# A change to a kernel

A Trainium2 kernel in raw Bass. Each change is traced through the code before it is run; then its result is given, and at the end why.

## The inputs

From the reference program:

~~~python
D_MODEL = 1024
BATCH = 1
SEQ = 1024
DEPTH = 1
CHUNK = 64
Q_BLOCK = 128
EPS = 1e-6
NEG_INF = -1e30
MLA_HEADS = 4
MLA_NOPE = 128
MLA_ROPE = 64
MLA_V = 128
Q_LORA = 256
KV_LORA = 128
ROPE_THETA = 10000.0
RWKV_HEADS = 8
RWKV_HD = 64
RWKV_W = RWKV_HEADS * RWKV_HD
DECAY_LORA = 64
AAA_LORA = 64
GATE_LORA = 128
LNX_EPS = 64e-5
MLA_OUT = MLA_HEADS * MLA_V
MIX_W = MLA_OUT + RWKV_W
MLA_IN = Q_LORA + KV_LORA + MLA_ROPE
RWKV_IN = 3 * RWKV_W + DECAY_LORA + AAA_LORA + GATE_LORA
IN_COLS = MLA_IN + RWKV_IN
MEM_TOKENS = 256
XA_HEADS = 4
XA_HD = D_MODEL // XA_HEADS
PEER_HEADS = 8
N_KEYS = 128
N_EXPERTS = N_KEYS * N_KEYS
PEER_TOPK = 16
PEER_QDIM = 256
PEER_HALF = PEER_QDIM // 2
TOKEN_BLOCK = 128
kernel_name = "hybrid_mla_rwkv7_peer_block"
~~~

The reference program's inputs, by name, type and shape:

~~~text
x: float32 [1, 1024, 1024]
mem: float32 [1, 256, 1024]
positions: int32 [1, 1024]
norm_mix_g: float32 [1, 1024]
w_in: float32 [1, 1024, 2240]
shift_mu: float32 [1, 1792]
q_norm_g: float32 [1, 256]
kv_norm_g: float32 [1, 128]
w_uq: float32 [1, 256, 768]
w_ukv: float32 [1, 128, 1024]
rw_w0: float32 [1, 512]
rw_w_up: float32 [1, 64, 512]
rw_a0: float32 [1, 512]
rw_a_up: float32 [1, 64, 512]
rw_g_up: float32 [1, 128, 512]
rw_k_k: float32 [1, 512]
rw_k_a: float32 [1, 512]
rw_r_k: float32 [1, 8, 64]
rw_lnx_w: float32 [1, 512]
rw_lnx_b: float32 [1, 512]
w_out: float32 [1, 1024, 1024]
norm_xa_g: float32 [1, 1024]
norm_mem_g: float32 [1, 1024]
xa_wq: float32 [1, 1024, 1024]
xa_wk: float32 [1, 1024, 1024]
xa_wv: float32 [1, 1024, 1024]
xa_wo: float32 [1, 1024, 1024]
norm_ffn_g: float32 [1, 1024]
peer_wq: float32 [1, 1024, 2048]
peer_keys: float32 [1, 8, 2, 128, 128]
expert_u: float32 [1, 16384, 1024]
expert_v: float32 [1, 16384, 1024]
final_norm_g: float32 [1024]
~~~

## The kernel

This version passes the check below. Parts that the changes do not touch are left out, as marked.

~~~python
from contextlib import ExitStack
import concourse.bass as bass
import numpy as np
from concourse import mybir
F32 = mybir.dt.float32
F32R = mybir.dt.float32r
I32 = mybir.dt.int32
U32 = mybir.dt.uint32
ALU = mybir.AluOpType
ACT = mybir.ActivationFunctionType
AX = mybir.AxisListType
P = 128
D = 1024
T = 1024
KC = D // P
NT = T // P
# ... lines 17 to 19 left out
ROPE = 64
# ... lines 21 to 28 left out
PH = 8
NK = 128
TOPK = 16
# ... lines 32 to 55 left out
    def sem(self, name):
        self.sems.append(self.nc.alloc_semaphore(f"{self.name}_{name}"))
        return self.sems[-1]
# ... lines 59 to 72 left out
def reduce_angle(nc, dve, out, turns, ang, quarter):
    nc.vector.tensor_scalar(out[:, :], ang[:, :], float(1.0 / TWO_PI), 0.25 * quarter, ALU.mult, ALU.add)
    dve.drain()
    nc.vector.tensor_scalar(turns[:, :], out[:, :], ROUNDER, -ROUNDER, ALU.add, ALU.add)
    dve.drain()
    nc.vector.scalar_tensor_tensor(out=out[:, :], in0=turns[:, :], scalar=-TWO_PI_A, in1=ang[:, :],
                                   op0=ALU.mult, op1=ALU.add)
    dve.drain()
    for part in (TWO_PI_B, TWO_PI_C):
        nc.vector.scalar_tensor_tensor(out=out[:, :], in0=turns[:, :], scalar=-part, in1=out[:, :],
# ... lines 83 to 88 left out
def build_constants(nc, consts, cols_d, x_d, xT, x_sums, weights, first_raw, positions, ang, sin):
    with Stage(nc, "const") as st:
        loaded, made = st.sem("loaded"), st.sem("made")
        pos_i, arg, turns = st.sb("pos_i", [ROPE, T], I32), st.sb("arg", [ROPE, T]), st.sb("turns", [ROPE, T])
# ... lines 93 to 125 left out
        def _(dve):
# ... lines 127 to 132 left out
            reduce_angle(nc, dve, arg, turns, ang, 0).then_inc(angle_ready, 1)
# ... lines 134 to 204 left out
    def __init__(self, nc, st, consts, src, gain=None, rstd=None, summed=None):
# ... lines 206 to 259 left out
    def __init__(self, nc, st, weights, n_tiles, x, first_raw, following, unroll=False):
# ... lines 261 to 282 left out
    def loads(self, sp, store=None):
# ... lines 284 to 312 left out
    def highs(self, act, after=None):
# ... lines 314 to 339 left out
    def products(self, pe, after=None):
# ... lines 341 to 421 left out
def mla_prepare_stage(nc, consts, feats, feats_d, ang, cos, sin, krope, wq, wkv, w_q, w_kv):
    with Stage(nc, "mprep") as st:
# ... lines 424 to 426 left out
        arg, turns, krot, kr = (st.sb(x, [ROPE, T]) for x in ("arg", "turns", "krot", "kr"))
# ... lines 428 to 476 left out
        def _(dve):
            reduce_angle(nc, dve, arg, turns, ang, 1).then_inc(angle_ready, 1)
# ... lines 479 to 497 left out
def mla_stage(nc, consts, feats, cos, sin, krope, mix, wq, wkv, w_q, w_kv, gates_d):
# ... lines 499 to 502 left out
    before = [sum(groups[:i]) for i in range(NT + 1)]
# ... lines 504 to 711 left out
        def sem(name, n):
            per_tile[name] = (st.sem(name), n)
            return name
# ... lines 715 to 1366 left out
def cross_attention_stage(nc, consts, qo, k, v):
    hd = D // XH
    scale = float(hd ** -0.5)
    with Stage(nc, "xa") as st:
# ... lines 1371 to 1399 left out
        def _(pe):
# ... lines 1401 to 1423 left out
                    pe.wait_ge(po_taken, h * 4 + (2 * s + a + 1))
                    for m in range(2):
                        last = nc.tensor.matmul(po[a][:, :], vh[:, m, a * P:(a + 1) * P], prT[:, m, :],
                                                start=(m == 0), stop=(m == 1))
                    last.then_inc(po_full, 1)
            def head(h, more):
                scores(h, 1)
                values(h, 0)
                if more:
                    scores(h + 1, 0)
                values(h, 1)
            scores(0, 0)
            each_head(pe, head)
        @block.scalar
        def _(act):
            def exps(h, s):
                act.wait_ge(max_ready, h * 2 + (s + 1))
                for i in range(4):
                    last = nc.scalar.activation(pr[s][:, i, :], x[s][:, i * MEM:(i + 1) * MEM], ACT.Exp,
                                                bias=mx[:, s, i:i + 1], scale=scale, accum_out=rsum[:, s, i:i + 1])
                last.then_inc(exp_done, 1)
            def transposed(h, s):
                for m in range(2):
                    act.wait_ge(pt_full, h * 4 + (2 * s + m + 1))
                    act.wait_ge(po_taken, h * 4 + (2 * s + 2))
                    nc.scalar.activation(prT[:, m, :], pt[m][:, :, :].rearrange("p a b -> p (a b)"),
                                         ACT.Copy).then_inc(pt_taken, 1)
            def head(h, more):
                transposed(h, 0)
                exps(h, 1)
                transposed(h, 1)
                if more:
                    exps(h + 1, 0)
            act.nop().then_inc(exp_done, 2)
            act.nop().then_inc(pt_taken, 2)
            exps(0, 0)
            each_head(act, head)
        @block.vector
        def _(dve):
            def maxima(h, s):
                dve.drain()
                dve.wait_ge(s_full, h * 2 + (s + 1))
                nc.vector.tensor_reduce(mx[:, s, :], x[s][:, :].rearrange("p (i m) -> p i m", m=MEM), AX.X, ALU.max)
                dve.drain()
                nc.vector.tensor_scalar(mx[:, s, :], mx[:, s, :], -scale, None, ALU.mult).then_inc(max_ready, 1)
            def normalize(h, s):
                dve.wait_ge(exp_done, h * 2 + (s + 3))
                nc.vector.reciprocal(rsum[:, s, :], rsum[:, s, :])
                dve.drain()
                nc.vector.tensor_tensor(pr[s][:, :, :], pr[s][:, :, :],
                                        rsum[:, s, :].unsqueeze(2).broadcast_to([P, 4, MEM]),
                                        ALU.mult).then_inc(probs_ready, 1)
            def outputs(h, s):
                for a in range(2):
                    dve.wait_ge(po_full, h * 4 + (2 * s + a + 1))
                    nc.vector.tensor_copy(qo[:, at(h * 2 + a), s * HALF:(s + 1) * HALF].rearrange(
                        "p a t -> p (a t)"), po[a][:, :]).then_inc(po_taken, 1)
            def head(h, more):
                normalize(h, 0)
                maxima(h, 1)
                outputs(h, 0)
                normalize(h, 1)
                if more:
                    maxima(h + 1, 0)
                outputs(h, 1)
            dve.nop().then_inc(po_taken, 2)
            maxima(0, 0)
            each_head(dve, head)
DENSE = NT - 2
PASSES = ((0, 1, 2), (3, 4, 5))
EARLY_SLOTS, PASS_SLOTS = 148, 28
RING_IN, RING_OUT = 8, 6
TD = DENSE * P
HD = TD // 2
UNITS = NT * PH
PIECES = 6
SPARSE = NT - DENSE
SLOTS = SPARSE * PH * TOPK
GROUP = 2
HOME_ROWS = 4
# ... lines 1504 to 1509 stand in the diff
            + [(head, tile) for head in range(PH) for tile in PASSES[1] + (looked_up if head >= 5 else ())])
def unit_pieces():
    at, slot = {}, FIRST_UNIT
    for n in range(UNITS):
        if slot < WT - 1:
            steps = ((0, 1, 2, 3, 4), (5, 6))
        elif slot < WT + NK:
            steps = ((0,), (1, 2, 3), (4,), (5, 6))
        else:
            steps = ((0,), (1,), (2,), (3,), (4,), (5, 6))
        for i, pieces in enumerate(steps):
            at.setdefault(slot + i, []).extend((n, piece) for piece in pieces)
        slot += len(steps) - 1
        if slot == WT - 1:
            slot = WT + 2
    return at
def peer_stage(nc, consts, h, high, low, rstd, first_raw, w_query, keys_d, expert_u, expert_uv, fin_row, scores_d, hidden_d, gates_d, h_d,
               out, low_home, high_home):
    LOW = -3.0e38
    RING = 3
    units = unit_order()
    pieces_at = unit_pieces()
    looked_up = [n for n, (head, tile) in enumerate(units) if tile >= DENSE]
    OUT = WT + NK
    with Stage(nc, "peer") as st:
        rest, late_rows, late_in = low_home["rest"], high_home["rows"], high_home["in"]
        raw = [first_raw] + [st.sb(f"raw{i}", [P, KC * P]) for i in (1, 2)]
        uh = [st.sb(f"uh{i}", [P, KC * P], F32R) for i in range(2)]
        ul = [st.sb(f"ul{i}", [P, KC * P], F32R) for i in range(2)]
        hid = [st.sb(f"hid{i}", [P, T]) for i in range(2)]
        ps = [st.psum(f"ps{i}", [P, 2, HALF]) for i in range(4)]
        sc, scw = [st.sb(f"sc{i}", [P, 2, NK]) for i in range(2)], st.sb("scw", [P, 2, NK])
        work = st.sb("work", [P, 4 * TOPK * TOPK])
        cand = work[:, 0:TOPK * TOPK].rearrange("p (a b) -> p a b", b=TOPK)
        candw = work[:, TOPK * TOPK:2 * TOPK * TOPK]
        sel = work[:, 2 * TOPK * TOPK:4 * TOPK * TOPK].rearrange("p (w a b) -> p w a b", w=2, b=TOPK)
        idx, gates = st.sb("idx", [P, UNITS, TOPK], U32), st.sb("gates", [P, UNITS, TOPK])
        identr = st.sb("identr", [P, P], F32R)
        pre = st.sb("pre", [P, SLOTS])
        with ExitStack() as home:
            keys = home.enter_context(nc.sbuf_tensor("peer_keys", [P, WT, NK], F32))
            sq = home.enter_context(nc.sbuf_tensor("peer_sq", [P, T], F32))
        xrow = [st.sb(f"xrow{i}", [P, D]) for i in range(SPARSE)]
        acc = [st.sb(f"acc{i}", [P, D]) for i in range(SPARSE)]
        with ExitStack() as home:
            q = [home.enter_context(nc.sbuf_tensor(f"peer_q{i}", [P, T], F32)) for i in range(2)]
            s = [home.enter_context(nc.sbuf_tensor(f"peer_s{i}", [P, NT, NK], F32)) for i in range(2)]
        with ExitStack() as home:
            early_rows = low_home["rows"] + [home.enter_context(nc.sbuf_tensor(f"peer_rows{i}", [P, 2 * D], F32))
                                             for i in range(HOME_ROWS, RING_IN)]
            prior_e, prior_g = (home.enter_context(nc.sbuf_tensor(f"peer_{x}", [P, DENSE, WRITTEN - 1, TOPK], F32))
                                for x in ("prior_e", "prior_g"))
        val = raw
        act_in = [st.sb(f"act_in{i}", [P, HALF]) for i in range(2)] + [hid[0][:, 0:HALF]]
        gat = [st.sb(f"gat{i}", [P, HALF]) for i in range(2)] + [hid[0][:, HALF:T]]
        vh = [st.sb(f"vh{i}", [P, D], F32R) for i in range(2)] + [uh[0]]
        vl = [st.sb(f"vl{i}", [P, D], F32R) for i in range(2)] + [ul[0]]
        ah, al = ([st.sb(f"{x}{i}", [P, HALF], F32R) for i in range(RING)] for x in ("ah", "al"))
        vals, ix, ixf = st.sb("vals", [P, 2, TOPK]), st.sb("ix", [P, 2, TOPK], U32), st.sb("ixf", [P, 2, TOPK])
        place, placef = st.sb("place", [P, 2, TOPK], U32), st.sb("placef", [P, 2, TOPK])
        e12, flat_e = st.sb("e12", [P, 2, TOPK]), st.sb("flat_e", [P, TOPK])
        cv, ci, gexp = st.sb("cv", [P, TOPK]), st.sb("ci", [P, TOPK], U32), st.sb("gexp", [P, TOPK])
        iota_i, iota = st.sb("iota_i", [P, TOPK], I32), st.sb("iota", [P, TOPK])
        sums, std = st.sb("sums", [P, NT]), st.sb("std", [P, NT])
        tok_i, tok = st.sb("tok_i", [P, NT], I32), st.sb("tok", [P, NT])
        nmax, gsum = st.sb("nmax", [P, 1]), st.sb("gsum", [P, 1])
        w_stored, w_taken, s_mm, s_ready, keys_ready = [st.sem(f"w_stored{i}") for i in range(2)], st.sem("w_taken"), st.sem(
            "s_mm"), st.sem("s_ready"), st.sem("keys_ready")
        sq_ready, sq_summed, std_ready, rstd_ready = (st.sem(x) for x in (
            "sq_ready", "sq_summed", "std_ready", "rstd_ready"))
# ... lines 1580 to 1586 stand in the diff
        u_high, u_low, mm_done, gelu_done = (st.sem(x) for x in ("u_high", "u_low", "mm_done", "gelu_done"))
        v_high, product, a_high, split_done, block_done = (st.sem(x) for x in (
            "v_high", "product", "a_high", "split_done", "block_done"))
        sums_full, half_out, other_out, squared, rooted, inverted, scaled_out, out_stored = (st.sem(x) for x in (
            "sums_full", "half_out", "other_out", "squared", "rooted", "inverted", "scaled_out", "out_stored"))
        sc_used, cv_ready, gate_exp, idx_ready, iota_ready = (st.sem(x) for x in (
            "sc_used", "cv_ready", "gate_exp", "idx_ready", "iota_ready"))
        gain_ready, rows_full, rows_taken, pre_done, gel_done, row_used = (st.sem(x) for x in (
            "gain_ready", "rows_full", "rows_taken", "pre_done", "gel_done", "row_used"))
        row_squared, row_rooted, row_inverted, row_done = (st.sem(x) for x in (
            "row_squared", "row_rooted", "row_inverted", "row_done"))
        block = st.block()
        gates_flat = gates_d.rearrange("j i t -> (j i t)").unsqueeze(1)
        done = [x[:, a * D:a * D + D] for x in late_in for a in range(2)]
        gain = rstd
        by_head = scores_d.rearrange("(h t) p w k -> h p w t k", h=PH)
        ss = ps[3][:, :, :].rearrange("p a (t k) -> p (a t) k", k=NK)
        def pair(i):
            return ps[i][:, :, :].rearrange("p a t -> p (a t)")
        def halves_of(i):
            return ps[i][:, :, 0:HD]
        def pieces_of(slot):
            return pieces_at.get(slot, [])
        def row_place(p):
            i, k = divmod(p, TOPK)
            return i % SPARSE, looked_up[i], k
        def ahead(b):
            return {OUT - 2: 0, OUT - 1: 1}.get(b)
# ... lines 1615 to 1622 stand in the diff
            g -= EARLY_SLOTS // GROUP
            return OUT + 13 + (g * 17) // 2 if g < PASS_SLOTS // GROUP else OUT + NK + 3 + 3 * (g - PASS_SLOTS // GROUP)
        groups = SLOTS // GROUP
        groups_at = {group_slot(g): g for g in range(groups)}
        gelu_at = {group_slot(g) + 1: g for g in range(groups)}
        sums_at = {group_slot(g) + 1: g for g in range(groups)}
        assert len(groups_at) == len(gelu_at) == len(sums_at) == groups
        row_end = max(sums_at) + 1
        def rows(p):
            if p < EARLY_SLOTS:
                return early_rows[p % RING_IN], early_ready[p % RING_IN], p // RING_IN + 1
            i = p - EARLY_SLOTS
            return late_rows[i % RING_OUT], late_ready[i % RING_OUT], i // RING_OUT + 1
        dense = [n for n, (head, tile) in enumerate(units) if tile < DENSE]
        def rows_by(i, k):
            if i < 7:
                return 0
            if i < 33:
                return min(EARLY_SLOTS, EARLY_SLOTS * ((i - 7) * TOPK + k + 1) // (26 * TOPK))
            return EARLY_SLOTS + (min(PASS_SLOTS, PASS_SLOTS * ((i - 34) * TOPK + k + 1) // (13 * TOPK)) if i > 33 else 0)
        @block.sync
        def _(sp):
            def load_scores(n):
                if n >= 2:
                    sp.wait_ge(sc_used, n - 1)
                head, tile = units[n]
                for i in range(2):
                    sp.wait_ge(w_stored[i], 16 * (head + 1))
                sp.dma_start(sc[n % 2][:, :, :], scores_d[head * NT + tile]).then_inc(sc_ready[n % 2], 16)
            def load_raw(b):
                if b >= 3:
                    sp.wait_ge(u_low, b - 2)
                sp.dma_start(raw[b % 3][:, :], w_query[b] if b < WT else expert_u[b - WT]).then_inc(raw_ready[b % 3], 16)
            def store_scores(j):
                sp.wait_ge(s_ready, j + 1)
                sp.dma_start(by_head[j // 2, :, j % 2], s[j % 2][:, :, :]).then_inc(w_stored[j % 2], 16)
            def load_out(q):
                p, c = divmod(q, NK)
                r, tiles = q % 3, PASSES[p]
                tokens, n = slice(tiles[0] * P, tiles[-1] * P + P), len(tiles) * P
                if q == 0:
                    sp.wait_ge(row_used, EARLY_SLOTS)
                if q < 3:
                    sp.wait_ge(u_low, OUT + q - 2)
                else:
                    sp.wait_ge(split_done, q - 2)
                if q == 2:
                    sp.wait_ge(stored[0], 16 * (NK // 2))
                sp.dma_start(val[r][:, :], expert_uv[c * P:(c + 1) * P, D:2 * D]).then_inc(in_ready[r], 16)
                if p == 0:
# ... lines 1673 to 1680 stand in the diff
                sp.wait_ge(h_stored, 16)
                sp.dma_start(rest[p][:, :, 0:len(tiles) * P],
                             h_d[:, :, tiles[0] * P:tiles[-1] * P + P].rearrange("k p t -> p k t")
                             ).then_inc(rest_ready[p], 16)
            def next_scores(slot):
                for n, piece in pieces_of(slot):
                    if piece == 4 and n + 2 < UNITS:
                        load_scores(n + 2)
            sp.nop().then_inc(raw_ready[0], 16)
            load_raw(1)
            sp.dma_start(keys[:, :, :], keys_d).then_inc(keys_ready, 16)
            load_raw(2)
            sp.dma_start(h_d.rearrange("k p t -> p k t"), h[:, :, :]).then_inc(h_stored, 16)
            for b in range(WT):
                load_raw(b + 3)
                if b >= 2:
                    store_scores(b - 2)
                if b == FIRST_UNIT:
                    load_scores(0)
                    load_scores(1)
                next_scores(b)
            for c in range(NK):
                if c < 2:
                    store_scores(WT - 2 + c)
                next_scores(WT + c)
                if c + 3 < NK:
                    load_raw(WT + c + 3)
                sp.wait_ge(gelu_done, c + 5)
                sp.dma_start(hidden_d[c][:, 0:TD], hid[c % 2][:, 0:TD]).then_inc(stored[c % 2], 16)
                if c >= NK - 4 and c < NK - 1:
                    load_out(c - (NK - 4))
            next_scores(OUT)
            sp.wait_ge(x_low, 2 * KC)
            sp.dma_start(gain[:, :], fin_row.broadcast_to([P, D])).then_inc(gain_ready, 16)
            for q in range(2, 2 * NK):
                if q > 2:
                    load_out(q)
                next_scores(OUT + q - 1)
                if q in (24, NK - 48):
                    load_rest(0 if q == 24 else 1)
                if q == NK + 8:
                    for i, tile in enumerate(PASSES[0]):
                        sp.wait_ge(scaled_out, i + 1)
                        sp.dma_start(out[tile * P:(tile + 1) * P, :], done[i][:, :]).then_inc(out_stored, 16)
            for i in range(SPARSE):
                sp.wait_ge(row_done, i + 1)
                sp.dma_start(out[TD + i * P:TD + i * P + P, :], acc[i][:, :]).then_inc(out_stored, 16)
            for i, tile in enumerate(PASSES[1]):
                sp.wait_ge(scaled_out, len(PASSES[0]) + i + 1)
                sp.dma_start(out[tile * P:(tile + 1) * P, :], done[i][:, :]).then_inc(out_stored, 16)
            sp.wait_ge(out_stored, 16 * NT)
            for i in range(2):
                sp.wait_ge(stored[i], 16 * (NK // 2))
        @block.gpsimd
        def _(pool):
            def look_up(p):
                n, k = row_place(p)[1:]
                buffer, ready, use = rows(p)
                pool.wait_ge(idx_ready, n + 1)
                if p == 0:
                    pool.wait_ge(h_stored, 16)
                    pool.wait_ge(rows_full, 2 * SPARSE)
                    pool.wait_ge(scaled, KC)
                    pool.wait_ge(s_mm, WT)
                    for i in range(2):
                        pool.wait_ge(w_stored[i], 16 * PH)
                if p < EARLY_SLOTS and p >= RING_IN:
                    pool.wait_ge(row_used, p - RING_IN + 1)
                if p == EARLY_SLOTS:
                    pool.wait_ge(mm_done, WT + NK)
                if p >= EARLY_SLOTS + RING_OUT:
                    pool.wait_ge(row_used, p - RING_OUT + 1)
                pool.indirect_dma_start(buffer[:, :], None, expert_uv,
                                        bass.IndirectOffsetOnAxis(ap=idx[:, n, k:k + 1], axis=0)).then_inc(ready, 16)
            nc.gpsimd.iota(iota_i[:, :], [[1, TOPK]], base=0, channel_multiplier=0).then_inc(iota_ready, 1)
            nc.gpsimd.iota(tok_i[:, :], [[P, NT]], base=0, channel_multiplier=1).then_inc(iota_ready, 1)
            turn = 0
# ... lines 1758 to 1777 stand in the diff
                for kc in range(KC):
                    if first:
                        pe.wait_ge(x_low, KC + kc + 1)
                    cols = slice(kc * P, kc * P + P)
                    for w, x in ((uh[i % 2], high), (uh[i % 2], low), (ul[i % 2], high)):
                        for a in range(2):
                            last = nc.tensor.matmul(ps[i][:, a, 0:HD], w[:, cols], x[:, kc, a * HD:(a + 1) * HD],
                                                    start=(kc == 0 and w is uh[i % 2] and x is high),
                                                    stop=(kc == KC - 1 and w is ul[i % 2]))
                last.then_inc(mm_done, 1)
            def product(b):
                i = b % 2
                for kc in range(KC):
                    if b == 0:
                        pe.wait_ge(x_low, kc + 1)
                    cols = slice(kc * P, kc * P + P)
                    for w, x in ((uh[i], high), (uh[i], low), (ul[i], high)):
                        for a in range(2):
                            last = nc.tensor.matmul(ps[i][:, a, :], w[:, cols], x[:, kc, a * HALF:(a + 1) * HALF],
                                                    start=(kc == 0 and w is uh[i] and x is high),
                                                    stop=(kc == KC - 1 and w is ul[i]))
                    if b == 1 and kc == 1:
                        sum_squares()
                last.then_inc(mm_done, 1)
            def sum_squares():
                pe.wait_ge(sq_ready, 1)
                for a in range(2):
                    part = slice(a * HALF, (a + 1) * HALF)
                    nc.tensor.matmul(ps[2][:, a, :], consts["ones"][:, :], rstd[:, part], start=True, stop=False)
                    last = nc.tensor.matmul(ps[2][:, a, :], consts["ones"][:, :], sq[:, part], start=False, stop=True)
                last.then_inc(sq_summed, 1)
            def scores(j):
                if j == 0:
                    pe.wait_ge(keys_ready, 16)
                pe.wait_ge(w_taken, j + 1)
                if j:
                    pe.wait_ge(s_ready, j)
                for t in range(NT):
                    last = nc.tensor.matmul(ss[:, t, :], q[j % 2][:, t * P:(t + 1) * P], keys[:, j, :],
                                            start=True, stop=True)
                last.then_inc(s_mm, 1)
            def token_rows(i):
                t = slice(TD + i * P, TD + i * P + P)
                if i:
                    pe.wait_ge(rows_taken, 2 * i)
                else:
                    pe.wait_ge(s_ready, WT)
                for f in range(KC):
                    for x in (high, low):
                        last = nc.tensor.matmul(ps[3][:, f // 4, (f % 4) * P:(f % 4 + 1) * P], x[:, f, t],
                                                identr[:, :], start=(f % 4 == 0 and x is high),
                                                stop=(f % 4 == 3 and x is low), skip_group_check=True)
                last.then_inc(rows_full, 1)
                for f in range(KC):
                    last = nc.tensor.matmul(ps[2][:, f // 4, (f % 4) * P:(f % 4 + 1) * P], h[:, f, t],
                                            consts["ident"][:, :], start=(f % 4 == 0), stop=(f % 4 == 3),
                                            skip_group_check=True)
                last.then_inc(rows_full, 1)
            for b in range(WT):
                pe.wait_ge(u_low, b + 1)
                if b >= 2:
                    pe.wait_ge(w_taken, b - 1)
                product(b)
                if b:
                    scores(b - 1)
            scores(WT - 1)
            for i in range(4):
                pe.wait_ge(u_low, WT + i + 1)
                if i == 2:
                    pe.wait_ge(rows_taken, 2 * SPARSE)
                block_in(i, i == 0)
                if i < SPARSE:
                    token_rows(i)
            with pe.Fori(1, NK // 4) as g:
                for i in range(4):
                    pe.wait_ge(u_low, g * 4 + (WT + i + 1))
                    pe.wait_ge(gelu_done, g * 4 + (i + 1))
                    block_in(i)
            def block_out(p, r, first_block=False, last_block=False):
                for i, tile in enumerate(PASSES[p]):
                    n = p * len(PASSES[0]) + i
# ... lines 1859 to 1897 left out
        def taken(eng, q):
            p, c = divmod(q, NK)
            if c == NK - 1:
                eng.wait_ge(sums_full, len(PASSES[0]) + p * len(PASSES[1]))
# ... lines 1902 to 1904 left out
        def _(act):
# ... lines 1906 to 1943 left out
            def highs_out(q):
                act.wait_ge(in_ready[q % 3], 48 * (q // 3 + 1))
                n = len(PASSES[q // NK]) * P
# ... lines 1947 to 1953 left out
            def halves():
                for i in range(len(PASSES[0])):
                    act.wait_ge(sums_full, i + 1)
                    nc.scalar.activation(done[i][:, 0:HALF], ps[i % 4][:, 0, :], ACT.Copy).then_inc(half_out, 1)
            def squares(p):
                first = p * len(PASSES[0])
                for i in range(len(PASSES[p])):
# ... lines 1961 to 1969 left out
                act.wait_ge(squared, first + len(PASSES[p]))
                part = slice(first, first + len(PASSES[p]))
                nc.scalar.activation(std[:, part], sums[:, part], ACT.Sqrt, bias=consts["eps"][:, 0:1],
                                     scale=1.0 / D).then_inc(rooted, 1)
            def row_squares():
                act.wait_ge(row_used, SLOTS)
                for i in range(SPARSE):
                    if i:
                        act.wait_ge(row_squared, i)
                    nc.scalar.activation(ul[1][:, :], acc[i][:, :], ACT.Square,
                                         accum_out=sums[:, DENSE + i:DENSE + i + 1]).then_inc(row_squared, 1)
                act.wait_ge(row_squared, SPARSE)
                nc.scalar.activation(std[:, DENSE:NT], sums[:, DENSE:NT], ACT.Sqrt, bias=consts["eps"][:, 0:1],
# ... lines 1983 to 2029 left out
        def _(dve):
# ... lines 2031 to 2055 left out
            def choose(n, piece):
# ... lines 2057 to 2073 left out
                if piece == 2:
                    for w in range(2):
                        nc.vector.max_index(ix[:, w, 8:16], vals[:, w, 8:16], scw[:, w, :])
                    nc.vector.tensor_tensor(cand[:, :, :], vals[:, 0, :].unsqueeze(2).broadcast_to([P, TOPK, TOPK]),
                                            vals[:, 1, :].unsqueeze(1).broadcast_to([P, TOPK, TOPK]), ALU.add)
# ... lines 2079 to 2087 left out
                if piece == 4:
                    nc.vector.max_index(ci[:, 8:16], cv[:, 8:16], candw[:, :])
                    dve.drain()
                    nc.vector.tensor_scalar(place[:, 0, :], ci[:, :], 4, None, ALU.logical_shift_right)
                    nc.vector.tensor_scalar(place[:, 1, :], ci[:, :], 15, None, ALU.bitwise_and)
                    dve.drain()
                    nc.vector.tensor_copy(placef[:, :, :], place[:, :, :])
                    dve.drain()
                    nc.vector.tensor_tensor(sel[:, :, :, :],
                                            placef[:, :, :].unsqueeze(3).broadcast_to([P, 2, TOPK, TOPK]),
                                            iota[:, :].unsqueeze(1).unsqueeze(1).broadcast_to([P, 2, TOPK, TOPK]),
                                            ALU.is_equal)
                if piece == 5:
                    nc.vector.tensor_tensor(sel[:, :, :, :], sel[:, :, :, :],
                                            ixf[:, :, :].unsqueeze(2).broadcast_to([P, 2, TOPK, TOPK]), ALU.mult)
# ... lines 2103 to 2107 left out
                    head, tile = units[n]
                    kept = tile < DENSE and head < WRITTEN - 1
                    e = prior_e[:, tile, head, :] if kept else flat_e[:, :]
# ... lines 2111 to 2114 left out
                    if kept:
                        last = nc.vector.tensor_copy(prior_g[:, tile, head, :], gates[:, n, :])
                    if tile >= DENSE:
# ... lines 2118 to 2123 left out
                if piece == 6 and earlier_heads(n):
                    head, tile = units[n]
                    m = head * TOPK
                    e = prior_e[:, tile, head, :] if head < WRITTEN - 1 else flat_e[:, :]
                    same = work[:, 0:TOPK * m].rearrange("p (k j) -> p k j", j=m)
                    nc.vector.tensor_tensor(same, e.unsqueeze(2).broadcast_to([P, TOPK, m]),
                                            prior_e[:, tile, 0:head, :].rearrange("p h k -> p (h k)").unsqueeze(1)
                                            .broadcast_to([P, TOPK, m]), ALU.is_equal)
                    dve.drain()
                    nc.vector.tensor_tensor(same, same,
                                            prior_g[:, tile, 0:head, :].rearrange("p h k -> p (h k)").unsqueeze(1)
                                            .broadcast_to([P, TOPK, m]), ALU.mult)
# ... lines 2136 to 2164 left out
            def multiply(q):
                n = len(PASSES[q // NK]) * P
# ... lines 2167 to 2169 left out
            def lows_out(q):
                n = len(PASSES[q // NK]) * P
# ... lines 2172 to 2180 left out
            def others():
                for i in range(len(PASSES[0])):
                    dve.wait_ge(sums_full, i + 1)
                    nc.vector.tensor_copy(done[i][:, HALF:D], ps[i % 4][:, 1, :]).then_inc(other_out, 1)
            def normalize(p):
                first = p * len(PASSES[0])
                part = std[:, first:first + len(PASSES[p])]
# ... lines 2188 to 2191 left out
                if p:
                    dve.wait_ge(out_stored, 16 * len(PASSES[0]))
                for i in range(len(PASSES[p])):
# ... lines 2195 to 2198 left out
            def row_normalize():
                dve.wait_ge(row_rooted, 1)
                nc.vector.reciprocal(std[:, DENSE:NT], std[:, DENSE:NT]).then_inc(row_inverted, 1)
# ... lines 2202 to 2204 left out
                for i in range(SPARSE):
                    nc.vector.scalar_tensor_tensor(out=acc[i][:, :], in0=acc[i][:, :],
                                                   scalar=std[:, DENSE + i:DENSE + i + 1], in1=gain[:, :],
# ... lines 2208 to 2259 left out
def build(nc, a, out):
    with ExitStack() as ctx:
# ... lines 2262 to 2273 left out
        scores_d = nc.dram_tensor("scores_d", (NT * PH, P, 2, NK), F32).ap()
# ... lines 2275 to 2316 left out
def layout(inputs):
# ... lines 2318 to 2320 left out
    def tiles(w):
# ... lines 2322 to 2330 left out
    out["w_in"] = tiles(np.concatenate([w_in[:, 0:m], w_in[:, r:r + 3 * RW], w_in[:, r + 3 * RW + 128:],
# ... lines 2332 to 2353 left out
    for name in ("w_out", "xa_wq", "xa_wo", "peer_wq"):
        out[name] = tiles(a[name][0])
    out["xa_wk"], out["xa_wv"] = (blocks(a[x][0], D // XH) for x in ("xa_wk", "xa_wv"))
    out["mem"] = np.ascontiguousarray(a["mem"][0].T).reshape(KC, P, MEM)
    out["peer_keys"] = np.ascontiguousarray(a["peer_keys"][0].reshape(2 * PH, NK, P).transpose(2, 0, 1))
# ... lines 2359 to 2375 left out
~~~

## The check

Each version is built for the chip and then run in the instruction-level simulator with its race detector on. The run must end, and the outputs must be finite and agree with the reference within bounds. A version can fail by a data race, a semaphore race, a deadlock, NaN or inf, wrong values, a read of memory that it has not written, or a refusal by the build. The simulator fills memory that was never written with NaN and refuses most reads of bytes that still belong to an earlier tile.

## Change 1, to the kernel above

~~~diff
--- before.py
+++ after.py
@@ -1504,6 +1504,7 @@
 WT = 2 * PH
 FIRST_UNIT = 3
 WRITTEN = 5
+ON_THE_WAY = 8
 def unit_order():
     looked_up = tuple(range(DENSE, NT))
     return ([(head, tile) for head in range(PH) for tile in PASSES[0] + (looked_up if head < 5 else ())]
@@ -1580,7 +1581,7 @@
         stored, sc_ready = ([st.sem(f"{x}{i}") for i in range(2)] for x in ("stored", "sc_ready"))
         raw_ready, in_ready = ([st.sem(f"{x}{i}") for i in range(3)] for x in ("raw_ready", "in_ready"))
         h_stored, rest_ready = st.sem("h_stored"), [st.sem(f"rest_ready{p}") for p in range(2)]
-        added = [st.sem(f"added{i}") for i in range(4)]
+        landed = [st.sem(f"landed{i}") for i in range(ON_THE_WAY)]
         early_ready = [st.sem(f"early_ready{i}") for i in range(RING_IN)]
         late_ready = [st.sem(f"late_ready{i}") for i in range(RING_OUT)]
         scaled, x_high, x_low = st.sem("scaled"), st.sem("x_high"), st.sem("x_low")
@@ -1615,8 +1616,6 @@
         def earlier_heads(n):
             head, tile = units[n]
             return tile < DENSE and 0 < head < WRITTEN
-        def scatters(head, tile):
-            return 16 * TOPK * (head + 1 + (PH if tile >= 4 else 0))
         def group_slot(g):
             if g < EARLY_SLOTS // GROUP:
                 return WT + 12 + (g * 3) // 2
@@ -1673,8 +1672,9 @@
                     sp.wait_ge(stored[c % 2], 16 * (c // 2 + 1))
                 sp.dma_start(act_in[r][:, 0:n], hidden_d[c][:, tokens]).then_inc(in_ready[r], 16)
                 if c == 0:
-                    for tile in tiles:
-                        sp.wait_ge(added[tile % 4], scatters(PH - 1, tile))
+                    scattered = sum(len(x) for x in PASSES[:p + 1]) * PH * TOPK
+                    for i in range(ON_THE_WAY):
+                        sp.wait_ge(landed[i], 16 * scattered // ON_THE_WAY)
                 sp.dma_start(gat[r][:, 0:n], gates_d[c][:, tokens]).then_inc(in_ready[r], 16)
             def load_rest(p):
                 tiles = PASSES[p]
@@ -1758,20 +1758,21 @@
             for i, n in enumerate(dense):
                 head, tile = units[n]
                 pool.wait_ge(idx_ready, n + 1)
-                if scatters(head - 1, tile):
-                    pool.wait_ge(added[tile % 4], scatters(head - 1, tile))
                 for k in range(TOPK):
+                    turns, place = divmod(i * TOPK + k, ON_THE_WAY)
+                    if turns:
+                        pool.wait_ge(landed[place], 16 * turns)
                     pool.indirect_dma_start(gates_flat, bass.IndirectOffsetOnAxis(ap=idx[:, n, k:k + 1], axis=0),
                                             gates[:, n, k:k + 1], None,
                                             compute_op=ALU.bypass if head < WRITTEN else ALU.add
-                                            ).then_inc(added[tile % 4], 16)
+                                            ).then_inc(landed[place], 16)
                     for p in range(turn, rows_by(i, k)):
                         look_up(p)
                     turn = max(turn, rows_by(i, k))
             for p in range(turn, SLOTS):
                 look_up(p)
-            for tile in range(4):
-                pool.wait_ge(added[tile], scatters(PH - 1, tile + 4 if tile + 4 < DENSE else tile))
+            for i in range(ON_THE_WAY):
+                pool.wait_ge(landed[i], 16 * len(dense) * TOPK // ON_THE_WAY)
         @block.tensor
         def _(pe):
             def block_in(i, first=False):
~~~

### Trace

1. The hunks in order.
   - `ON_THE_WAY = 8`: a new module constant.
   - `added` (4 semaphores) becomes `landed` (8 semaphores).
   - `scatters(head, tile)` is deleted.
   - In `load_out`, at `c == 0`, the waits ahead of the `gat` load from `gates_d` change to `landed` counts.
   - In the Pool loop, the per-unit wait on `added[tile % 4]` goes. A per-DMA wait on `landed[place]` comes in, and the increment moves to `landed[place]`. The local names `turns` and `place` are new.
   - Pool's closing waits become eight waits on `landed`.

2. Names. `place` is also an SBUF tensor of the stage, `st.sb("place", [P, 2, TOPK], U32)`, used by `choose` on the Vector engine. Does `turns, place = divmod(...)` overwrite it? The assignment stands inside `def _(pool)`, so Python makes it local to that function. `choose` lives in another function and still closes over the tensor. Within the Pool function, `look_up` uses `row_place(p)` and not `place`. `turn` and `turns` are separate names, so the look-up cursor is untouched. In `load_out`, `i` and `scattered` are locals with no other use there. No printed line outside the hunks uses `added` or `scatters`; left-out lines are not judged.

3. The order of the DMAs. `DENSE` is 6, `PASSES` is (0,1,2) and (3,4,5). `unit_order` gives, for each head, the three tiles of pass 0 and sometimes the looked-up tiles, and then the same for pass 1. `dense` removes tiles 6 and 7. So dense unit i has head i // 3 in pass 0 for i = 0..23, and pass 1 for i = 24..47. There are 48 * 16 = 768 scatters; scatter m = 16i + k uses `landed[m % 8]` with `turns = m // 8`.

4. Semaphore values by hand.
   - m = 0..7: `turns` is 0, no wait, and each increments its own semaphore by 16.
   - m = 8: waits `landed[0]` >= 16, which scatter 0 alone can supply.
   - m = 384 (first of pass 1): place 0, turns 48, waits for 768. The earlier users of `landed[0]` are m = 0, 8, ..., 376, which are 48 DMAs and exactly 768.
   - m = 767: place 7, turns 95, waits for 1520; after it the value is 1536.

   The Trainium skill's DMA page says that a shared semaphore with two DMAs in flight can meet a wait early, because the engines' +1 writes mix, and that each in-flight slot needs its own. Here scatter m is issued only after scatter m - 8 reached its full count, so one DMA per semaphore is ever in flight. Each threshold needs every increment issued on that semaphore before it. The question of a semaphore race on Pool's waits closes on that.

5. The removed wait. The old code held head h on a tile until head h - 1 on the same tile had landed. This matters because heads 0..4 overwrite (`ALU.bypass`) with sums of equal experts, and heads 5..7 accumulate. The skill says an accumulate beside another access to the same bytes loses additions, and that DMAs on the same queue are not ordered. Is the order still there? The first scatter of unit u is m = 16u. Pool has by then executed the waits of every scatter up to 16u - 1, covering 0..16u - 9, and its own wait adds 16u - 8. The previous head on the same tile is unit u - 3, whose last scatter is 16(u - 3) + 15 = 16u - 33. That is 25 scatters inside the completed range. Example: head 1 tile 0 is unit 3, m = 48, with 0..40 landed; head 0 tile 0 ended at m = 15. At head 5 tile 0, the first add, unit 15 has m = 240 with 0..232 landed, and head 4 tile 0 ended at 207. Pass 1 starts on other tiles. The order is kept, by counts on the issuing engine itself.

6. What may overlap now: up to eight neighbouring scatters. Two of them are either different k of one unit or lie in two consecutive dense units, such as (head 0, tile 2) with (head 1, tile 0). Consecutive units always differ in tile. The kernel loads `gates_d[c][:, tokens]`, so tiles occupy different token columns. For one unit, the k differ in chosen pair for each token. The old loop already issued all sixteen k of one unit without waiting for any of them to land and let different tiles overlap, so the window is only narrower. The lines forming the flat index are left out, but no new kind of overlap appears.

7. The reader on SP. For p = 0, `scattered = 3 * 8 * 16 = 384`, and each wait is 16 * 384 // 8 = 768. Could pass-1 increments reach 768 before pass 0 landed? The 49th user of `landed[i]` is itself issued only after Pool saw 768 there, so 768 means the 48 pass-0 users. For p = 1, `scattered = 768` and the wait is 1536, reached only by all 96 users. Both divisions are exact. The later `gat` loads of a pass follow these waits on SP, so their reads follow the writes. While pass 0 is read, pass 1 may be scattering to token columns 384..767, disjoint from 0..383.

8. Deadlock. Each new Pool wait names a DMA already issued on Pool, which ends without any later instruction. The `idx_ready` waits and `look_up` calls stay where they were, with the same `rows_by` counts. SP's wait stands at the same place, `load_out(0)` called when c = NK - 4, and needs the same pass-0 units as the old one. No new cycle arises, since the added waits depend on DMA completion only.

9. Operands and end of stage. The indirect DMA keeps its operands and `compute_op`; only its semaphore changes, still +16. The stage needs four more semaphores: the printed peer stage goes from about 76 to 80, against the 256 on the core, of which some are reserved. Pool's closing waits are 16 * 48 * 16 // 8 = 1536 on all eight, equal to the final values, so no scatter is outstanding at the end. Pool's source reads of `gates` and `idx` are still behind `idx_ready >= n + 1`.

10. Weighing. No fault was found. The riskiest access is the accumulate of a later head into a tile that an earlier head wrote, now without its own wait. It is closed by `pool.wait_ge(landed[place], 16 * turns)` on every scatter, since the same tile returns 33 scatters later and only eight may be outstanding. The forecast is that the version runs to its end with the same values, perhaps at a different pace.

Verdict before the run: it passes the check (chance of passing: 92 in 100).

### Result

The version passed the check. It also gave the right result on a Trainium2 chip.

## Why change 1 passed

A near version failed with a semaphore race:

~~~text
SemaphoreRace: Pool (I-7046) waits for semaphore $123 peer_added0 >= 16, which can be met by Pool (I-7022) (incremented it to 16) and also by Pool (I-7043) (incremented it to 128): on hardware the wait may pass after either.
~~~

From that version to this one (the hunks that bear on the fault; 3 others are left out):

~~~diff
--- before.py
+++ after.py
@@ -1582,5 +1582,5 @@
         raw_ready, in_ready = ([st.sem(f"{x}{i}") for i in range(3)] for x in ("raw_ready", "in_ready"))
         h_stored, rest_ready = st.sem("h_stored"), [st.sem(f"rest_ready{p}") for p in range(2)]
-        added = [st.sem(f"added{i}") for i in range(4)]
+        landed = [st.sem(f"landed{i}") for i in range(ON_THE_WAY)]
         early_ready = [st.sem(f"early_ready{i}") for i in range(RING_IN)]
         late_ready = [st.sem(f"late_ready{i}") for i in range(RING_OUT)]
@@ -1754,8 +1753,4 @@
                 pool.indirect_dma_start(buffer[:, :], None, expert_uv,
                                         bass.IndirectOffsetOnAxis(ap=idx[:, n, k:k + 1], axis=0)).then_inc(ready, 16)
-            def await_landed(scatter):
-                if scatter >= 0:
-                    head, tile = units[dense[scatter // TOPK]]
-                    pool.wait_ge(added[tile % 4], scatters(head - 1, tile) + 16 * (scatter % TOPK + 1))
             nc.gpsimd.iota(iota_i[:, :], [[1, TOPK]], base=0, channel_multiplier=0).then_inc(iota_ready, 1)
             nc.gpsimd.iota(tok_i[:, :], [[P, NT]], base=0, channel_multiplier=1).then_inc(iota_ready, 1)
@@ -1764,12 +1759,12 @@
                 head, tile = units[n]
                 pool.wait_ge(idx_ready, n + 1)
-                if scatters(head - 1, tile):
-                    pool.wait_ge(added[tile % 4], scatters(head - 1, tile))
                 for k in range(TOPK):
-                    await_landed(i * TOPK + k - ON_THE_WAY)
+                    turns, place = divmod(i * TOPK + k, ON_THE_WAY)
+                    if turns:
+                        pool.wait_ge(landed[place], 16 * turns)
                     pool.indirect_dma_start(gates_flat, bass.IndirectOffsetOnAxis(ap=idx[:, n, k:k + 1], axis=0),
                                             gates[:, n, k:k + 1], None,
                                             compute_op=ALU.bypass if head < WRITTEN else ALU.add
-                                            ).then_inc(added[tile % 4], 16)
+                                            ).then_inc(landed[place], 16)
                     for p in range(turn, rows_by(i, k)):
                         look_up(p)
~~~

The riskiest spot is several indirect DMAs in flight while Pool waits for the oldest one. `turns, place = divmod(i * TOPK + k, ON_THE_WAY)` gives scatter m the semaphore `landed[m % 8]`. `pool.wait_ge(landed[place], 16 * turns)` lets it issue only after m - 8 has its full count, so each semaphore has one DMA in flight and one set of increments can meet each wait.

The near version made the same wait through `await_landed`, on `added[tile % 4]`, which the sixteen scatters of a unit share. Its message has one Pool instruction bring `peer_added0` to 16 and another bring it to 128, with a wait for 16 open. 128 is 8 * 16, so the second is the eighth scatter on it; the waiter is likely the ninth, waiting for the first. The rule comes from the message and from the Trainium skill's DMA page: one semaphore per in-flight slot, because a later DMA's increments can fill the count.

The dropped per-head wait is covered too. The same tile's previous head ended at scatter 16u - 33, and unit u starts once 0 to 16u - 8 have landed, so the bypass writes and later adds keep their order.

The trace in hindsight. Step 4 decided it, with step 5 for the dropped wait; 768, 1520 and 1536, and the 25-scatter margin, recount correctly. Step 4 raised the very hazard the near version hit and closed it with the one-DMA-per-semaphore argument. Step 6 rested on left-out lines for the index that keeps one unit's scatters apart; the simulator and the chip run found no wrong value there. Step 5's remark on sums of equal experts also leans on left-out lines of `choose`. The result settles the open doubts on the reader's waits and on deadlock for these inputs.

To carry over. When a change lets several DMAs overlap and waits for the oldest, check that the semaphore waited on gets no increment that the wait does not count and that is ordered neither after the wait nor after the increments it counts, and that the new window still covers the order that each removed wait gave.
